# A change to a kernel

A Trainium2 kernel in raw Bass. Each change is traced through the code before it is run; then its result is given, and at the end why.

## The inputs

From the reference program:

~~~python
D_MODEL = 1024
BATCH = 1
SEQ = 512
DEPTH = 1
GRID_W = 64
CTX_LEN = 256
MIX_WIDTH = D_MODEL
HG_WIDTH = MIX_WIDTH // 2
HG_HEADS = 4
HG_KDIM = 128
HG_KEYS = HG_HEADS * HG_KDIM
HG_VDIM = HG_WIDTH // HG_HEADS
SC_WIDTH = MIX_WIDTH - HG_WIDTH
CONV_W = 3
CHUNK = 32
N_EXPERTS = 16
EC_CAPACITY = 2
EXPERT_DFF = 2 * D_MODEL
N_MOD = 6
EPS = 1e-6
IN_COLS = 3 * HG_KEYS + 2 * HG_WIDTH + 3 * SC_WIDTH
PLE_DIM = 256
NSA_HEADS = 8
NSA_GROUPS = 2
NSA_HPG = NSA_HEADS // NSA_GROUPS
HEAD_DIM = 64
CMP_LEN = 32
CMP_STRIDE = 16
CMP_HIDDEN = 256
SEL_LEN = 64
SEL_TOP = 16
WINDOW = 512
Q_BLOCK = 128
FORCE_SCORE = 1e4
CONV_CH = 512
CONV_WIDTH = 31
D_FF = 2816
FFN_CONV_WIDTH = 3
NEG = -1e30
NSA_Q = NSA_HEADS * HEAD_DIM
NSA_KV = 3 * 2 * NSA_GROUPS * HEAD_DIM
NSA_GATE = 3 * NSA_HEADS
CONV_IN = 2 * CONV_CH
MERGE = 2 * D_MODEL
N_IN = NSA_Q + NSA_KV + NSA_GATE + CONV_IN + MERGE
_drawn_inputs = setup_inputs
def setup_inputs(seed=0):
    out = dict(first_inputs(seed))
    for name, value in second_inputs(seed + 1).items():
        if name != "x":
            out[name + "_2"] = value
    return out
def setup_inputs(seed=0):
    import zlib
    import numpy as np
    out = dict(_drawn_inputs(seed))
    spreads = {}
    factors = {'ctx': 7.592,
     'c_ctx': 8.0,
     'norm_mix': 4.583,
     'norm_ffn': 7.118,
     'hg_norm': 8.0,
     'g_mix_2': 2.791,
     'cmp_pos_k_2': 24.063,
     'cmp_pos_v_2': 22.939,
     'conv_b_2': 4.027,
     'conv_ln_g_2': 2.899,
     'conv_ln_b_2': 8.0,
     'b_conv_out_2': 4.956,
     'ffn_conv_b_2': 4.112,
     'g_ple_2': 27.463}
    for name, (base, spread) in spreads.items():
        noise = np.random.default_rng([zlib.crc32(name.encode()), seed]).standard_normal(out[name].shape)
        drawn = base * np.exp(spread * noise) if base else spread * noise
        out[name] = jnp.asarray(drawn.astype(out[name].dtype))
    for name, factor in factors.items():
        out[name] = (out[name] * factor).astype(out[name].dtype)
    return out
~~~

## The kernel

This version passes the check below. Parts that the changes do not touch are left out, as marked.

~~~python
from contextlib import ExitStack
import concourse.bass as bass
from concourse import mybir
F32 = mybir.dt.float32
F32R = mybir.dt.float32r
I32 = mybir.dt.int32
ALU = mybir.AluOpType
ACT = mybir.ActivationFunctionType
AX = mybir.AxisListType
P = 128
T = 512
D = 1024
# ... lines 13 to 17 left out
SEMS = (
    "hi", "lo_v", "pe_gla",
    "pe_pre", "pe_ada", "pe_proj", "pe_scores", "pe_scan", "pe_inter", "pe_fill", "pe_mix", "pe_route", "pe_gather",
    "pe_half", "pe_up", "pe_down", "pe_comb", "pe_sq", "pe_z", "pe_cmp", "pe_att", "pe_val", "pe_mrg", "pe_ffn", "pe_ple", "pe_fin",
    "consts", "stage0", "cp0", "acc", "a_pre", "v_pre", "adatmp", "adaR", "adaT", "uh", "hx", "ul_v",
    "a_proj", "v_proj", "a_gla", "v_gla", "state", "a_fill", "v_fill", "g_y",
    "a_mix", "v_mix", "xt", "sq", "sqs", "wsq", "a_route", "v_route", "pe_back", "xt_back", "v_gather", "a_up", "v_up", "hT", "ys",
# ... lines 25 to 33 left out
def build_program(nc, I, out):
    ctx = ExitStack()
    with ctx:
        s = {n: ctx.enter_context(nc.semaphore("s_" + n)) for n in DMA_SEMS + SEMS}
        at, bank_of, count = {}, {}, {}
        def up(ins, name, *key):
            ins.then_inc(s[name], 1)
            count[name] = at[(name, *key)] = at[name] = count.get(name, 0) + 1
        def so_far(name):
            return count.get(name, 0)
        def val(name, *key):
            return at.get((name, *key) if key else name, 1) if counting else at[(name, *key) if key else name]
        NW = 53120
        M = 24832
        def lay(name, at_, n, kind):
            if at_ == 0:
                with nc.sbuf_tensor(name, [P, n], kind) as piece:
                    return piece
            with nc.sbuf_tensor(f"below_{name}", [P, at_], F32), nc.sbuf_tensor(name, [P, n], kind) as piece:
# ... lines 53 to 177 left out
        last, ssq, red = small[:, 118:122], small[:, 122:138], small[:, 138:142]
# ... lines 179 to 306 left out
        ZF, VI, ZB, QC, GC, GATEC, VC_, GATEB, WO = range(9)
# ... lines 308 to 372 left out
        def sync(sp):
# ... lines 374 to 421 left out
            sp.wait_ge(s["v_gla"], val("v_gla", "gates", 1))
# ... lines 423 to 503 left out
        def moe_used(n):
# ... lines 505 to 507 left out
            return ("pe_down", p, r - 8) if r >= 8 else ("pe_up", p, r // 4, r % 4)
# ... lines 509 to 524 left out
        def tensor(pe):
            turn = {"order": list(range(8)), "i": 0}
# ... lines 527 to 530 left out
            def take(key, *reader):
                b = turn["order"][turn["i"] % len(turn["order"])]
                turn["i"] += 1
                after(b)
                free[b], bank_of[key] = reader, b
                return banks[b]
            def claim(b, key, *reader):
                after(b)
                free[b], bank_of[key] = reader, b
                return banks[b]
            def hold(key, *reader):
                o = take(key, *reader)
                i_ = turn["i"] % len(turn["order"])
                turn["order"] = [x_ for x_ in turn["order"][i_:] + turn["order"][:i_] if x_ != bank_of[key]]
                turn["i"] = 0
                return o
            def let_go(key):
                i_ = turn["i"] % len(turn["order"])
                turn["order"] = turn["order"][i_:] + turn["order"][:i_] + [bank_of[key]]
                turn["i"] = 0
# ... lines 551 to 556 left out
            def three(o, wh, wl, xh, xl, first, last):
                pe.matmul(o, wh, xh, start=first, stop=False)
                pe.matmul(o, wl, xh, start=False, stop=False)
                return pe.matmul(o, wh, xl, start=False, stop=last)
            def three_of_four(os_, ws, xs, first, last):
# ... lines 562 to 566 left out
                for o, w in zip(os_, wh):
                    ins = pe.matmul(o, w, xl, start=False, stop=last)
# ... lines 569 to 595 left out
            def ada_columns(q, a, *bs):
                key = ("ada", q)
                if a == SCALE:
                    claim(bs[0], key, "adatmp", q) if bs else take(key, "adatmp", q)
# ... lines 600 to 608 left out
            def ada_turned(q, *bs):
                o = claim(bs[0], ("adaT", q), "adaT", q) if bs else take(("adaT", q), "adaT", q)
# ... lines 611 to 632 left out
            turn["order"] = [4, 5, 6, 7]
# ... lines 634 to 675 left out
            turn["order"], turn["i"] = [0, 1, 2, 3], 0
# ... lines 677 to 682 left out
            turn["order"], turn["i"] = [4, 5, 6, 7], 0
            for t in range(4):
                o = take(("vtok", t), "a_proj", "vtok", t)
                up(project_tokens(o, VI, t, UH, UL), "pe_proj", "vtok", t)
                if t == 0:
                    pe.wait_ge(s["rows"], 16 * len(rows1))
                    o = claim(0, ("pt2",), "v_pre", "pt2")
# ... lines 690 to 711 left out
            def ada_rows():
                pe.wait_ge(s["consts"], val("consts", "ones256"))
                pe.wait_ge(s["acc"], val("acc", 31))
                for b in range(2):
                    o = claim(b, ("adaR", b), "adaR", b)
# ... lines 717 to 720 left out
            def ada_rest():
                o = claim(3, ("adaR",), "adaT", "rest")
# ... lines 723 to 729 left out
            def conv(which, j):
                c, reader = VC_, ("v_fill", "u", j)
                o = take(("cv", which, j), *reader)
                up(project(o[:, :], c, j, UH, UL), "pe_fill", which, j)
            def conv_half(which, j, half):
                c, reader = (GATEB, ("v_fill", "yb", j)) if which == "b" else (GATEC, ("a_fill", "c", j))
                if half == 0:
                    claim(6, ("cv", which, j), *reader)
# ... lines 738 to 740 left out
            def gla(d):
                K = gK[d]
                pe.wait_ge(s["v_gla"], val("v_gla", "gates", d))
# ... lines 744 to 792 left out
                turn["order"], turn["i"] = [4, 5, 7], 0
# ... lines 794 to 798 left out
                turn["order"], turn["i"] = [4, 5, 6, 7], 0
# ... lines 800 to 818 left out
            def square_sum(g, *reader):
                o = take(("st", g), *reader)
# ... lines 821 to 824 left out
            turn["order"] = [0, 1, 2, 3]
# ... lines 826 to 837 left out
            turn["order"] = list(range(8))
# ... lines 839 to 870 left out
            route_sums(6)
            let_go(("st", 1))
            spare = turn["order"].pop()
            def keep_busy(n):
                for _ in range(n):
                    pe.matmul(banks[spare][:, 0:256], ident, ones256, start=True, stop=True)
            def token_rows(t, half, js=range(4)):
                if js[0] == 0:
                    take(("h2", t, half), "a_route", "h2", t, half)
                o = banks[bank_of["h2", t, half]]
                for j in js:
                    ins = pe.transpose(o[:, 128 * j:128 * j + 128], XT[:, 4 * half + j, 128 * t:128 * t + 128], ident)
                if js[-1] == 3:
                    up(ins, "pe_route", "h2", t, half)
            o = take(("aff",), "v_route", "affl")
            pe.wait_ge(s["v_route"], val("v_route", "lg"))
            for t in range(4):
                ins = pe.matmul(o[:, 64 * t:64 * t + 64], sums[:, 128 * t:128 * t + 128], fold2, start=True, stop=True)
            up(ins, "pe_route", "aff")
            token_rows(0, 0)
            token_rows(0, 1)
            keep_busy(4)
            o = take(("affT",), "v_route", "rep", 0)
            pe.wait_ge(s["v_route"], val("v_route", "affn"))
            for t in range(4):
                ins = pe.transpose(o[0:16, 128 * t:128 * t + 128], aff[:, t, :], ident)
            up(ins, "pe_route", "affT")
            keep_busy(10)
            for r in range(2, 8):
                t, half = divmod(r, 2)
                for step, js in (("max", (0, 1)), ("rep", (2, 3))):
                    pe.wait_ge(s["v_route"], val("v_route", step, r))
                    token_rows(t, half, js)
                    if (r, step) != (7, "rep"):
                        keep_busy(1)
            o = take(("left",), "v_route", "hitT")
            pe.wait_ge(s["v_route"], val("v_route", "rep", 7))
            for t in range(4):
                ins = pe.transpose(o[:, 16 * t:16 * t + 16], wk[0][:, 128 * t:128 * t + 128], ident[0:16, 0:16])
            up(ins, "pe_route", "left")
            o = take(("place",), "v_route", "slotT")
            pe.wait_ge(s["v_route"], val("v_route", "hitT"))
            pe.matmul(o[:, 0:64], earlier, flat(slotT), start=True, stop=False, skip_group_check=True)
            for b in range(1, 4):
                ins = pe.matmul(o[:, 16 * b:64], ones256[:, 0:128], flat(slotT)[:, 0:64 - 16 * b], start=False, stop=b == 3,
                                skip_group_check=True)
            up(ins, "pe_route", "place")
            keep_busy(2)
            def gather(p, k):
                i = p % 2
                o = take(("xs", p, k), "v_gather", "xs", p, k)[:, 0:128]
                pe.wait_ge(s["v_gather"], val("v_gather", "sp", p, *(() if p else ("first",))))
                for t in range(4):
                    if p == 0 and t == 2:
                        pe.wait_ge(s["v_gather"], val("v_gather", "sp", p))
                    pe.wait_ge(s["a_route"], val("a_route", "h2", t, k // 4))
                    ins = pe.matmul(o, H2[:, t, 256 * (k // 2) + k % 2:256 * (k // 2) + 256:2], Sp[i][:, t, :],
                                    start=t == 0, stop=t == 3)
                up(ins, "pe_gather", "xs", p, k)
            def gates(p):
                i = p % 2
                o = take(("sgT", p), "v_gather", "sgT", p)
                pe.wait_ge(s["v_gather"], val("v_gather", "sg", p))
                up(turn_blocks(o, [Sg[:, t, :] for t in range(4)]), "pe_gather", "sgT", p)
            def combine(p, d):
                o = take(("cb", p, d), "xt", "moe", p, d)
                if p == 7 and d > 3:
                    pe.wait_ge(s["v_fin1"], val("v_fin1", "ys"))
                else:
                    pe.wait_ge(s["ys"], val("ys", p, 1 if p < 7 else 0 if d else "first"))
                pe.wait_ge(s["v_gather"], val("v_gather", "sgT", p))
                up(pe.matmul(o[:, :], ys[:, 128 * d:128 * d + 128], SgT[p % 2], start=True, stop=True), "pe_comb", p, d)
            def landed_block(n):
                if n == 15:
                    pe.wait_ge(s["mx"], 16)
                    return lambda c: once_x[:, c:c + 512]
                if n == 7:
                    pe.wait_ge(s["my"], 32)
                    return lambda c: once_y[:, c:c + 512] if c < 3072 else once_z[:, c - 3072:c - 2560]
                i = SLOT_OF[n]
# ... lines 951 to 974 stand in the diff
                up(turn_blocks(o, [ab[:, 512 * fc + 128 * j:512 * fc + 128 * j + 128] for j in range(4)]), "pe_up", "h", p, fc)
            def turn_back(j):
                o = take(("back", j), "xt_back", j)
                pe.wait_ge(s["v_route"], val("v_route", "rootd"))
                for t in range(4):
                    ins = pe.matmul(o[:, 128 * t:128 * t + 128], H2[:, t, 128 * j:128 * j + 128], rootd[:, t, :],
                                    start=True, stop=True)
                up(ins, "pe_back", j)
            def ple_turned(j):
                o = take(("pt", j), "a_ple", "pt", j)
                pe.wait_ge(s["ptok"], 16)
                up(turn_blocks(o, [ptok[:, t, 128 * j:128 * j + 128] for t in range(4)]), "pe_ple", "pt", j)
            def ple_product(n):
                t, h = divmod(n, 2)
                o = take(("e", n), "a_ple", "e", n)
                pe.wait_ge(s["wple"], 16)
                pe.wait_ge(s["a_ple"], val("a_ple", "pt", 1))
                for k in range(2):
                    ins = pe.matmul(o[:, :], ptokT[:, k, 128 * t:128 * t + 128], ple[:, k, 512 * h:512 * h + 512],
                                    start=k == 0, stop=k == 1)
                up(ins, "pe_ple", "e", n)
            turn["order"], turn["i"] = [6, 7, 4, 5], 0
# ... lines 997 to 1008 stand in the diff
                        gather(p, 2 * k + 2)
                        gather(p, 2 * k + 3)
                    else:
                        expert_up(p, 0, k, (gates, p))
                turn["order"], turn["i"] = [0, 1, 2, 3], 0
                for k in range(4):
                    if p < 7 and 0 < k < 3:
                        expert_up(p, 1, k, (gather, p + 1, 2 * k - 2))
                        gather(p + 1, 2 * k - 1)
                    else:
                        expert_up(p, 1, k)
                    if p == 5:
                        ple_product(k)
# ... lines 1022 to 1027 stand in the diff
                        gather(p + 1, k)
                o = [claim(4 + f, ("y", p, f), *(("v_fin1", "ys") if p == 7 and f else ("ys", p, f))) for f in range(2)]
                for k in range(4):
                    ws = [landed_block(24 * p + 16 + 2 * k + e) for e in range(2)]
                    pe.wait_ge(s["hT"], val("hT", p, k))
                    for r in range(4):
                        for f in range(2):
                            for e in range(2):
                                if p == 7 and f == 0 and (k, r) in ((2, 2), (3, 2), (3, 3)):
                                    pe.wait_ge(s[f"{'mg' if k == 2 else 'mh' if r == 2 else 'mq'}{e}"], 16)
                                ins = pe.matmul(o[f][64 * e:64 * e + 64, :], hT[:, 4 * k + r, 64 * e:64 * e + 64],
# ... lines 1039 to 1045 stand in the diff
                        gather(p + 1, k_)
                    if p == 4 and k < 2:
                        ple_turned(k)
                    if p == 5:
                        ple_product(4 + k)
                    if p == 1:
                        turn_back(2 * k)
# ... lines 1053 to 1060 stand in the diff
                pe.wait_ge(s["sqs"], val("sqs", 2, 7))
                pe.matmul(st2[0:32, :], ones256[:, 0:32], wsum2, start=True, stop=True)
                up(pe.matmul(st2[32:64, :], onesD[:, 0:32], sum2, start=True, stop=True), "pe_sq", 2, 7, 0)
            def u2_ready(gen, k):
                pe.wait_ge(s["u2h"], val("u2h", gen, k))
                pe.wait_ge(s["u2l_v"], val("u2l_v", gen, k))
            def four(c, os_, gen, xh, xl, between=()):
                wh, wl = tiles(c, 8)
                for k in range(8):
                    weights(c, k, 8)
                    if gen:
                        u2_ready(gen, k)
                    else:
                        pe.wait_ge(s["v_mrg"], val("v_mrg", "ml", k))
                    zs = [slice(128 * j, 128 * j + 128) for j in range(4)]
                    ins = three_of_four([o[:, :] for o in os_], ([wh[:, k, z] for z in zs], [wl[:, k, z] for z in zs]),
                                        (xh[:, k, :], xl[:, k, :]), k == 0, k == 7)
                    if k == 2:
                        for f_, *arg in between:
                            f_(*arg)
                return ins
            for d in range(3):
                combine(7, d)
            cg = [claim(2 + j, ("cg2", j), "v_z", "cgm", j) for j in range(4)]
            wh, wl = tiles(CG, 8)
            cols4 = [slice(128 * j, 128 * j + 128) for j in range(4)]
            for k in range(8):
                pe.wait_ge(s["hi"], val("hi", CG, k // 2 if k else "first"))
                pe.wait_ge(s["u2h"], val("u2h", 1, k))
                for j, z in enumerate(cols4):
                    pe.matmul(cg[j][:, :], wh[:, k, z], U2H[:, k, :], start=k == 0, stop=False)
                pe.wait_ge(s["lo_v"], val("lo_v", CG, k // 2 if k else "first"))
                for j, z in enumerate(cols4):
                    pe.matmul(cg[j][:, :], wl[:, k, z], U2H[:, k, :], start=False, stop=False)
                pe.wait_ge(s["u2l_v"], val("u2l_v", 1, k))
                for j, z in enumerate(cols4):
                    ins = pe.matmul(cg[j][:, :], wh[:, k, z], U2L[:, k, :], start=False, stop=k == 7)
                if k < 5:
                    combine(7, k + 3)
            up(ins, "pe_z", "cg")
            two_sums()
            for j in range(4):
                if j == 1:
                    for name, row in (("rr", 0), ("r1", 32)):
                        o = take((name,), "a_fin1", name)
                        pe.wait_ge(s["a_fin1"], val("a_fin1", "root"))
                        up(pe.matmul(o[:, :], ident[row:row + 32, row:row + 1].to_broadcast([32, P]), roots[row:row + 32, :],
                                     start=True, stop=True), "pe_z", name)
                    o = claim(6, ("rt",), "v_fin1", "rt")
                    for t in range(4):
                        ins = pe.transpose(o[:, 64 * t:64 * t + 64], roots[:, 128 * t:128 * t + 128], ident[0:64, 0:64])
                    up(ins, "pe_z", "rt")
                    turn["order"], turn["i"] = [1, 7, 2, 3, 6, 4, 5, 0], 0
                o = claim(0, ("ci", j), "v_z", "ci", j) if j == 0 else take(("ci", j), "v_z", "ci", j)
                up(project(o[:, :], CV, j, U2H, U2L), "pe_z", "ci", j)
            def columns(c, c0, m, i):
                o = take(("ct", i), "a_z", "ct", i)
                wh, wl = tiles(c, 8)
                for k in range(8):
                    weights(c, k, 8)
                    ins = three(o[0:m, :], wh[:, k, c0:c0 + m], wl[:, k, c0:c0 + m], U2H[:, k, :], U2L[:, k, :], k == 0, k == 7)
                up(ins, "pe_z", "ct", i)
            def gate_columns():
                o = take(("ct", 2), "a_z", "ct", 2)
                pe.wait_ge(s["v_z"], val("v_z", "wg"))
                for r in range(2):
                    for g in range(4):
                        ins = pe.matmul(o[32 * g:32 * g + 32, :], WG[:, 2 * g + r, :], XT[:, 2 * g + r, :],
                                        start=r == 0, stop=r == 1)
                up(ins, "pe_z", "ct", 2)
            def to_tokens(i, m):
                o = take(("tk", i), "v_z", "tk", i)
                pe.wait_ge(s["a_z"], val("a_z", "ct", i))
                for t in range(4):
                    z = slice(128 * t, 128 * t + 128)
                    if i < 2:
                        ins = pe.transpose(o[:, m * t:m * t + m], ct[i][0:m, z], ident[0:m, 0:m])
                    else:
                        ins = pe.matmul(o[:, m * t:m * t + m], ct[i][:, z], fold4, start=True, stop=True)
                up(ins, "pe_z", "tk", i)
# ... lines 1141 to 1162 left out
            for i in range(4):
# ... lines 1164 to 1168 left out
                else:
                    if i == 1:
                        turn["order"], turn["i"] = [2, 3, 4, 5, 6, 7], 0
# ... lines 1172 to 1175 left out
            def hidden_rows():
                o = claim(0, ("cm",), "a_cmp", "rows")
# ... lines 1178 to 1184 left out
            def hidden_turned():
                o = claim(1, ("cmT",), "a_cmp", "hid")
                pe.wait_ge(s["a_cmp"], val("a_cmp", "rows"))
                up(turn_blocks(o, [hrow[:, 128 * h:128 * h + 128] for h in range(2)]), "pe_cmp", "hid")
            def second_layer():
                o = claim(0, ("cmo",), "v_cmp", "vc")
# ... lines 1191 to 1199 left out
            def compressed():
                pe.wait_ge(s["v_cmp"], val("v_cmp", "kc"))
                for b in range(2):
                    o = take(("pc", 1), "v_att", "pc", 3) if b else claim(1, ("pc", 0), "v_att", "pc", 1)
# ... lines 1204 to 1214 left out
            def turned(un, g):
                Pb = scored_at(un)
                pe.wait_ge(s["g_att"], val("g_att", un, g, 3))
                for n, kts in enumerate(([0], [1], [2, 3])):
                    reader = "turned_v" if n == 1 else "turned_a"
                    o = take(("pT", un, g, n), reader, un, g, n)
# ... lines 1221 to 1232 left out
            def values(un):
# ... lines 1234 to 1240 left out
                for kt in range(4):
                    n = min(kt, 2)
                    reader = "turned_v" if n == 1 else "turned_a"
                    for g in range(2):
                        pe.wait_ge(s[reader], val(reader, un, g, n))
# ... lines 1246 to 1272 left out
            turn["order"], turn["i"] = list(range(8)), 0
# ... lines 1274 to 1321 left out
            def residual_turned(t, h):
                key, reader = ("ht", t, h), ("v_ple" if h else "a_ple", "ht", t, h)
                o = take(key, *reader) if h else claim(bank_of["dn", t], key, *reader)
# ... lines 1325 to 1344 left out
            gates = [take(("pg", t, 0), "a_ple", "pg", t, 0) for t in range(4)]
            for k in range(8):
                weights(PG, k, 8)
                u2_ready(4, k)
                for t in range(4):
                    z = slice(128 * t, 128 * t + 128)
                    ins = three(gates[t][:, :], V2H[:, k, z], V2L[:, k, z], wh[:, k, :], wl[:, k, :], k == 0, k == 7)
# ... lines 1352 to 1363 left out
        def scalar(a):
# ... lines 1365 to 1431 left out
            def ctx_gate(d):
# ... lines 1433 to 1443 left out
                a.wait_ge(s["v_proj"], val("v_proj", "last", d))
                for h in range(4):
                    up(a.activation(cB[:, h, :], cB[:, h, :], ACT.Exp, scale=-1.0, bias=last[:, h:h + 1]),
                       "a_proj", "cexp", d, h)
            def gates(d):
                K = gK[d]
                a.wait_ge(s["v_proj"], val("v_proj", "s0", 1))
                a.wait_ge(s["a_proj"], val("a_proj", "sigb" if d else "sig", 3))
                if d:
                    a.wait_ge(s["pe_scan"], val("pe_scan", 0, 14))
                else:
                    a.wait_ge(s["acc"], val("acc", 31))
                for h in range(4):
                    l_, o_, _ = gate_scalars(d, h)
                    up(a.activation(gB[:, h, :], K[:, h, :], ACT.Ln, scale=o_, bias=l_), "a_gla", "ln", d, h)
                a.wait_ge(s["v_gla"], val("v_gla", "k", d))
                if d:
                    a.wait_ge(s["pe_scores"], val("pe_scores", 0, 3))
                    a.wait_ge(s["state"], val("state", 0, 14))
                a.activation(dec, gB.rearrange("p h (n c) -> p h n c", c=32)[:, :, :, 0 if d else 31], ACT.Exp)
                up(a.activation(gE, gB, ACT.Exp, scale=-1.0), "a_gla", "e", d)
                if d:
                    a.wait_ge(s["pe_inter"], val("pe_inter", 0, 3))
                up(a.activation(gD, gB, ACT.Exp), "a_gla", "d", d)
# ... lines 1468 to 1502 left out
            gates(0)
# ... lines 1504 to 1517 left out
            gates(1)
# ... lines 1519 to 1569 left out
            for p in range(8):
                a.wait_ge(s["pe_up"], val("pe_up", p, 0, 3))
                if p:
                    a.wait_ge(s["v_up"], val("v_up", p - 1, 3))
                for fc in range(4):
                    up(a.activation(stm[:, fc, :], bank("up", p, 0, fc)[:, :], ACT.Silu), "a_up", p, fc)
# ... lines 1576 to 1580 left out
                for fc in range(5):
                    if fc < 4:
                        a.wait_ge(s["pe_up"], val("pe_up", "h", p, fc))
                        up(copy(flat(hT[:, 4 * fc:4 * fc + 4, :]), bank("hT", p, fc)[:, :]), "hT", p, fc)
                    if p == 1 and fc:
                        for j in (2 * fc - 2, 2 * fc - 1):
                            a.wait_ge(s["pe_back"], val("pe_back", j))
                            up(copy(XT[:, j, :], bank("back", j)[:, :]), "xt_back", j)
                    if p == 4 and 0 < fc < 3:
                        a.wait_ge(s["pe_ple"], val("pe_ple", "pt", fc - 1))
                        up(copy(ptokT[:, fc - 1, :], bank("pt", fc - 1)[:, :]), "a_ple", "pt", fc - 1)
                    if p == 5 and 0 < fc < 4:
                        ple_kept(3 + fc)
# ... lines 1594 to 1835 left out
        def vector(v):
# ... lines 1837 to 1922 left out
            def ctx_gate(d):
# ... lines 1924 to 1930 left out
                up(v.tensor_copy(last, cB[:, :, 0 if d else 255]), "v_proj", "last", d)
# ... lines 1932 to 1953 left out
            def gates(d):
                K = gK[d]
                v.wait_ge(s["a_gla"], val("a_gla", "ln", d, 3))
                for h in range(4):
                    _, o_, n_ = gate_scalars(d, h)
                    x_ = gB[:, h, ::-1] if d else gB[:, h, :]
                    v.tensor_tensor_scan(x_, resets, x_, 0.0, ALU.mult, ALU.add)
                    ins = v.tensor_scalar(K[:, h, :], K[:, h, :], n_, o_, ALU.mult, ALU.add)
                up(ins, "v_gla", "k", d)
                if d:
                    gated(0)
                v.wait_ge(s["a_gla"], val("a_gla", "e", d))
                up(v.tensor_tensor(gE, gE, K, ALU.mult), "v_gla", "ek", d)
                v.wait_ge(s["a_gla"], val("a_gla", "d", d))
                v.wait_ge(s["a_proj"], val("a_proj", "q", 3))
                v.tensor_tensor(gD, gD, qT, ALU.mult)
                db = dec.rearrange("p h n -> p (h n)").unsqueeze(2).to_broadcast([P, 64, 32])
                v.wait_ge(s["v_gla"], val("v_gla", "ek", d))
                up(v.tensor_tensor(K.rearrange("p h (n c) -> p (h n) c", c=32), gE.rearrange("p h (n c) -> p (h n) c", c=32),
                                   db, ALU.mult), "v_gla", "gates", d)
# ... lines 1974 to 2000 left out
            gates(0)
# ... lines 2002 to 2072 left out
            gates(1)
# ... lines 2074 to 2137 left out
            own_wait("v_route")
            up(v.tensor_reduce(red, aff, AX.X, ALU.max), "v_route", "mx")
            own_wait("v_route")
            up(v.tensor_tensor(aff, aff, rb, ALU.subtract), "v_route", "affs")
            v.wait_ge(s["a_route"], val("a_route", "affe"))
            up(v.tensor_reduce(red, aff, AX.X, ALU.add), "v_route", "sm")
            own_wait("v_route")
            up(v.reciprocal(red, red), "v_route", "rs")
            own_wait("v_route")
            up(v.tensor_tensor(aff, aff, rb, ALU.mult), "v_route", "affn")
            v.wait_ge(s["pe_route"], val("pe_route", "affT"))
            for r in range(8):
                o8 = top[:, 8 * r:8 * r + 8]
                left = wk[r % 2] if r else bank("affT")[0:16, :]
                own_wait("v_route")
                up(v.max(o8, left), "v_route", "max", r)
                own_wait("v_route")
                up(v.match_replace(out=wk[1 - r % 2], in_to_replace=o8, in_values=left, imm_value=-1.0), "v_route", "rep", r)
            v.wait_ge(s["pe_route"], val("pe_route", "left"))
            up(v.tensor_scalar(flat(slotT), bank("left")[:, 0:64], 0.0, None, ALU.is_lt), "v_route", "hitT")
            own_wait("v_route")
            v.wait_ge(s["pe_route"], val("pe_route", "place"))
            up(v.scalar_tensor_tensor(out=flat(slotT), in0=bank("place")[:, 0:64], scalar=1.0, in1=flat(slotT),
                                      op0=ALU.add, op1=ALU.mult), "v_route", "slotT")
            def gather_masks(p):
                i = p % 2
                s4 = Sp[i].rearrange("p t (e s) -> p t e s", e=2)
                io = iota1.unsqueeze(1).unsqueeze(1).to_broadcast([P, 4, 2, 64])
                sl = slotT[:, :, 2 * p:2 * p + 2].unsqueeze(3).to_broadcast([P, 4, 2, 64])
                af = aff[:, :, 2 * p:2 * p + 2].unsqueeze(3).to_broadcast([P, 4, 2, 64])
                if p > 1:
                    v.wait_ge(s["pe_gather"], val("pe_gather", "sgT", p - 2))
                else:
                    v.wait_ge(s["v_route"], val("v_route", "slotT"))
                if p:
                    up(v.tensor_tensor(s4, io, sl, ALU.is_equal), "v_gather", "sp", p)
                else:
                    up(v.tensor_tensor(s4[:, 0:2], io[:, 0:2], sl[:, 0:2], ALU.is_equal), "v_gather", "sp", p, "first")
                    up(v.tensor_tensor(s4[:, 2:4], io[:, 2:4], sl[:, 2:4], ALU.is_equal), "v_gather", "sp", p)
            def gate_mask(p):
                s4, g4 = (z.rearrange("p t (e s) -> p t e s", e=2) for z in (Sp[p % 2], Sg))
                af = aff[:, :, 2 * p:2 * p + 2].unsqueeze(3).to_broadcast([P, 4, 2, 64])
                v.wait_ge(s["v_gather"], val("v_gather", "sp", p))
                if p:
                    v.wait_ge(s["pe_gather"], val("pe_gather", "sgT", p - 1))
                up(v.tensor_tensor(g4, s4, af, ALU.mult), "v_gather", "sg", p)
            def gather(p, ks):
                if p > 1:
                    v.wait_ge(s["pe_up"], val("pe_up", p - 2, 1, 3))
                for k in ks:
                    v.wait_ge(s["pe_gather"], val("pe_gather", "xs", p, k))
                    up(v.tensor_scalar(xsT[p % 2][:, k, :], bank("xs", p, k)[:, 0:128],
                                       mperm[:, k:k + 1], mperm[:, 8 + k:9 + k], ALU.mult, ALU.add), "v_gather", "xs", p, k)
            def gates(p):
                v.wait_ge(s["pe_gather"], val("pe_gather", "sgT", p))
                if p > 1:
                    v.wait_ge(s["pe_comb"], val("pe_comb", p - 2, 7))
                up(v.tensor_copy(SgT[p % 2], bank("sgT", p)[:, :]), "v_gather", "sgT", p)
            def combine(p, ds):
                for d in ds:
                    v.wait_ge(s["pe_comb"], val("pe_comb", p, d))
                    if p == 0:
                        v.wait_ge(s["xt_back"], val("xt_back", d))
                    up(v.scalar_tensor_tensor(out=XT[:, d, :], in0=bank("cb", p, d)[:, :], scalar=adaT[:, 40 + d, 0:1],
                                              in1=XT[:, d, :], op0=ALU.mult, op1=ALU.add), "xt", "moe", p, d)
            gather_masks(0)
            gather(0, range(8))
            for t in range(4):
                ins = v.tensor_scalar(rootd[:, t, :], ident, roott[:, t:t + 1], None, ALU.mult)
            up(ins, "v_route", "rootd")
            gate_mask(0)
            gates(0)
            up(v.tensor_tensor(gain12, col["norm_final"], col["g_mix"], ALU.mult), "v_fin1", "gain")
            up(v.tensor_tensor(nfw, col["norm_final"], col["norm_final"], ALU.mult), "v_fin1", "nf2")
            own_wait("v_fin1")
            up(v.tensor_scalar(nfw, nfw, EPS, 1.0 / D, ALU.add, ALU.mult), "v_fin1", "nfw")
            for p in range(8):
                if p > 1:
                    combine(p - 1, range(8))
                if p < 7:
# ... lines 2218 to 2233 stand in the diff
                    combine(0, range(8))
                if p < 2:
                    gates(p + 1)
            def first_rest(key, z):
                v.wait_ge(s["hi"], val("hi", CG, key))
                up(v.tensor_tensor(low_part(CG)[:, z], whole(CG)[:, z], high_part(CG)[:, z].bitcast(F32), ALU.subtract),
                   "lo_v", CG, key)
            def weighted_squares(d):
                v.wait_ge(s["sq"], val("sq", 2, d, 0))
                if d == 0:
                    ins = v.tensor_scalar(wsum2, sq2[0], nfw[:, 0:1], None, ALU.mult)
                else:
                    own_wait("wsq")
                    ins = v.scalar_tensor_tensor(out=wsum2, in0=sq2[d % 2], scalar=nfw[:, d:d + 1], in1=wsum2,
                                                 op0=ALU.mult, op1=ALU.add)
                up(ins, "wsq", d)
                if d:
                    add_squares(2, d)
            def projected_rest(d):
                v.wait_ge(s["u2h"], val("u2h", 1, d))
                v.wait_ge(s["xt"], val("xt", "moe", 7, d))
                up(v.scalar_tensor_tensor(out=U2L[:, d, :], in0=XT[:, d, :], scalar=gain12[:, d:d + 1],
                                          in1=U2H[:, d, :].bitcast(F32), op0=ALU.mult, op1=ALU.subtract), "u2l_v", 1, d)
            v.wait_ge(s["pe_down"], val("pe_down", 7, 3))
            v.wait_ge(s["pe_comb"], val("pe_comb", 6, 7))
            up(v.tensor_copy(ys[:, 512:1024], bank("y", 7, 1)[:, :]), "v_fin1", "ys")
            combine(7, [0])
            first_rest("first", slice(0, 512))
            combine(7, [1])
            projected_rest(0)
            first_rest(0, slice(512, 1024))
            for d in range(1, 8):
                if d < 7:
                    combine(7, [d + 1])
                projected_rest(d)
                weighted_squares(d - 1)
                if d in (1, 3, 5):
                    v_divide(v, CG, [d // 2 + 1])
            weighted_squares(7)
            def normed(gen, d, gain, r_):
                if d > 1:
                    v.wait_ge(s["u2l_v"], val("u2l_v", gen, d - 2))
                f = FTS[gen][d % 2]
                up(v.scalar_tensor_tensor(out=f, in0=XT[:, d, :], scalar=gain[:, d:d + 1], in1=r_, op0=ALU.mult, op1=ALU.mult),
                   "v_norm", gen, d)
            def normed_rest(gen, d):
                v.wait_ge(s["u2h"], val("u2h", gen, d))
                up(v.tensor_tensor(U2L[:, d, :], FTS[gen][d % 2], U2H[:, d, :].bitcast(F32), ALU.subtract), "u2l_v", gen, d)
            v.memset(small[:, 208:272], 0.0)
            v.memset(flat(WG), 0.0)
            for r_ in RB:
                ins = v.memset(r_[:, :, :, 31:32], 0.0)
            up(ins, "v_z", "pad")
            v_divide(v, CV)
            v.wait_ge(s["pe_z"], val("pe_z", "cg"))
            v.wait_ge(s["a_fin1"], val("a_fin1", "rr"))
            for j in range(4):
                up(v.tensor_tensor(CO[:, j, :], bank("cg2", j)[:, :], rr, ALU.mult), "v_z", "cgm", j)
            cw2 = col["conv_w_2"]
            tap = [0]
            def conv_taps(n):
                for _ in range(n):
                    both, n = divmod(tap[0], 62)
                    s_, j = n // 2, 2 * both + n % 2
                    tap[0] += 1
                    if s_ == 0:
                        ins = v.tensor_scalar(CO[:, j, :], CI[:, j, :], cw2[:, 120 + j:121 + j], col["conv_b"][:, j:j + 1],
                                              ALU.mult, ALU.add)
                    else:
                        k = 4 * (30 - s_) + j
                        v.wait_ge(s["taps"], val("taps", j, s_ - 1))
                        ins = v.scalar_tensor_tensor(out=CO[:, j, s_:], in0=CI[:, j, :T - s_], scalar=cw2[:, k:k + 1],
                                                     in1=CO[:, j, s_:], op0=ALU.mult, op1=ALU.add)
                    up(ins, "taps", j, s_)
            v.wait_ge(s["pe_z"], val("pe_z", "rt"))
            up(v.tensor_copy(rt, v3(bank("rt")[:, 0:256], 4)[:, :, 0]), "v_fin1", "rt")
            own_wait("v_fin1")
            up(v.tensor_scalar(nrt, rt, -1.0, None, ALU.mult), "v_fin1", "nrt")
            for j in range(4):
                v.wait_ge(s["pe_z"], val("pe_z", "ci", j))
                up(v.tensor_tensor(CI[:, j, :], bank("ci", j)[:, :], rr, ALU.mult), "v_z", "ci", j)
                v.wait_ge(s["a_z"], val("a_z", "cg", j))
                own_wait("v_z")
                up(v.tensor_tensor(CI[:, j, :], CI[:, j, :], CO[:, j, :], ALU.mult), "v_z", "cm", j)
                own_wait("v_z")
                if j:
# ... lines 2320 to 2713 left out
def kernel(**inputs):
# ... lines 2715 to 2720 left out
    for name in _INS:
        a = _np.ascontiguousarray(inputs[name])
        arrays[f"in_{name}_dram"] = a
        aps[name] = nc.dram_tensor(f"in_{name}_dram", a.shape, _mybir.dt.from_np(a.dtype), kind="ExternalInput").ap()
    out = nc.dram_tensor("out_0_dram", (1, 512, 1024), _mybir.dt.float32, kind="ExternalOutput").ap()
# ... lines 2726 to 2728 left out
~~~

## The check

Each version is built for the chip and then run in the instruction-level simulator with its race detector on. The run must end, and the outputs must be finite and agree with the reference within bounds. A version can fail by a data race, a semaphore race, a deadlock, NaN or inf, wrong values, a read of memory that it has not written, or a refusal by the build. The simulator fills memory that was never written with NaN and refuses most reads of bytes that still belong to an earlier tile.

## Change 1, to the kernel above

~~~diff
--- before.py
+++ after.py
@@ -951,24 +951,26 @@
                 pe.wait_ge(s[f"m{i}"], 16 * FILLED[n])
                 return lambda c: moe_slot[i][:, c:c + 512]
             def expert_up(p, kind, k, *between):
-                if k == 0:
-                    for fc in range(4):
-                        reader = ("v_up", p, fc) if kind else ("a_up", p, fc)
-                        claim(4 * kind + fc, ("up", p, kind, fc), *reader)
                 ws = [landed_block(24 * p + 8 * kind + 2 * k + e) for e in range(2)]
                 for r in range(2):
                     pe.wait_ge(s["v_gather"], val("v_gather", "xs", p, 2 * k + r))
                     for fc in range(4):
+                        if k + r == 0:
+                            claim(4 * kind + fc, ("up", p, kind, fc), "v_up" if kind else "a_up", p, fc)
                         o = banks[4 * kind + fc]
                         for e in range(2):
                             ins = pe.matmul(o[64 * e:64 * e + 64, :], xsT[p % 2][:, 2 * k + r, 64 * e:64 * e + 64],
                                             ws[e](2048 * r + 512 * fc), start=k == 0 and r == 0, stop=k == 3 and r == 1)
+                        if kind == 1 and k == 3 and r == 1 and fc < 3:
+                            up(ins, "pe_up", p, "last", fc)
                     if r == 0 and p == 0:
                         up(ins, "pe_half", kind, k)
                     if r == 0:
                         for f_, *arg in between:
                             f_(*arg)
                 up(ins, "pe_up", p, kind, k)
+                if kind == 1 and k == 3:
+                    at["pe_up", p, "last", 3] = at["pe_up", p, kind, k]
             def turn_h(p, fc):
                 o = take(("hT", p, fc), "hT", p, fc)
                 pe.wait_ge(s["v_up"], val("v_up", p, fc))
@@ -997,12 +999,12 @@
             gather(0, 0)
             gather(0, 1)
             for p in range(8):
-                turn["order"], turn["i"] = [6, 7, 4, 5] if p else [4, 5, 6, 7], 0
+                turn["order"], turn["i"] = [4, 5, 6, 7], 0
                 for k in range(4):
                     if p == 1:
                         expert_up(p, 0, k)
                     elif p:
-                        expert_up(p, 0, k, (combine, p - 1, 2 * k))
+                        expert_up(p, 0, k, *(((gates, 2),) if p == 2 and k == 0 else ()), (combine, p - 1, 2 * k))
                         combine(p - 1, 2 * k + 1)
                     elif k < 3:
                         expert_up(p, 0, k)
@@ -1022,6 +1024,8 @@
                 if 1 < p < 7:
                     gates(p + 1)
                 turn_h(p, 0)
+                if p == 7:
+                    turn_h(p, 1)
                 later = {0: (5, 6), 1: (7,)} if p in (0, 5) else {}
                 if p < 7:
                     for k in range(4, 5 if later else 8):
@@ -1039,7 +1043,7 @@
                                                 ws[e](1024 * r + 512 * f), start=k + r == 0, stop=k == 3 and r == 3)
                         if r == 1 and p == 0:
                             up(ins, "pe_half", 2, k)
-                        if r == 1 and k < 3:
+                        if r == 1 and k < 3 and (p < 7 or k):
                             turn_h(p, k + 1)
                     up(ins, "pe_down", p, k)
                     for k_ in later.get(k, ()):
@@ -1053,8 +1057,8 @@
                         turn_back(2 * k + 1)
                         combine(0, 2 * k)
                         combine(0, 2 * k + 1)
-                if p < 2:
-                    gates(p + 1)
+                    if p == 0 and k == 2:
+                        gates(1)
             st2 = claim(6, ("st", 2), "a_fin1", "ln")
             turn["order"], turn["i"] = [7, 0, 1], 0
             def two_sums():
@@ -2218,16 +2222,16 @@
                     gather_masks(p + 1)
                     gate_mask(p + 1)
                     gather(p + 1, range(4))
-                    if p > 1:
-                        gates(p + 1)
-                v.wait_ge(s["pe_up"], val("pe_up", p, 1, 3))
                 if p:
                     v.wait_ge(s["pe_up"], val("pe_up", "h", p - 1, 3))
                 for fc in range(4):
+                    v.wait_ge(s["pe_up"], val("pe_up", p, "last", fc))
                     v.wait_ge(s["a_up"], val("a_up", p, fc))
                     o = ab[:, 512 * fc:512 * fc + 512].rearrange("a (k p) -> a p k", k=4)
                     up(v.tensor_tensor(o, bank("up", p, 1, fc).rearrange("a (p k) -> a p k", k=4),
                                        stm[:, fc, :].rearrange("a (p k) -> a p k", k=4), ALU.mult), "v_up", p, fc)
+                    if 1 < p < 7 and fc == 1:
+                        gates(p + 1)
                 if p < 7:
                     gather(p + 1, range(4, 8))
                 if p == 1:
~~~

### Trace

1. Hunks in order.
 a. `expert_up`: the four claims move from ahead of `landed_block` into the `fc` loop at `k + r == 0`, banks `4*kind+fc`. In kind 1, k=3, r=1, fc 0..2, `up(ins, "pe_up", p, "last", fc)` adds three increments, and key `last,3` aliases `(p,1,3)`.
 b. The kind 0 order becomes [4,5,6,7] for every p. `gates(2)` on PE moves into `expert_up(2,0,0)`.
 c. `turn_h(7,1)` moves ahead of the down loop, and `(p < 7 or k)` drops it at k=0.
 d. PE `gates(1)` moves to p=0, down k=2; the old `if p < 2` tail goes.
 e. Vector: the wait on `pe_up p,1,3` becomes a per-fc wait on `last`. `gates(p+1)` for 1<p<7 moves behind v_up fc=1.

2. Claims. Is any bank written before its claim? At k=0, r=0 the claim for fc stands directly before the matmuls on `banks[4 * kind + fc]`. The `between` calls run after the fc loop of r=0, so all four claims come first and the claims and takes keep their relative order. The reader arguments form the same tuple as before. `bank_of["up",p,kind,fc]` is set as before. Nothing is lost.

3. Increments on pe_up. Could one matmul be incremented twice, or a value be reached early? For fc<3, `ins` is the e=1 matmul of that fc. The closing `up(ins, "pe_up", p, kind, k)` takes the fc=3 one. `pe_half` is attached only at r==0. Each has one increment. The values are consecutive: if (p,1,2) is n, then last,0..2 are n+1..n+3 and (p,1,3)=n+4, which is also last,3. The Trainium skill's tensor engine page says matmuls complete in program order, so reaching n+1 means the e=0 and e=1 matmuls of fc=0 are complete, with stop set. Only PE raises this semaphore in the printed code. `val` looks up full keys, and `(p,"last",fc)` collides with neither `("h",p,fc)` nor `(p,kind,k)`. The `moe_used` return line reads `("pe_up", p, r // 4, r % 4)`, still a recorded key.

4. Vector reads while PE writes. At last,0 the vector engine reads bank 4 while PE writes 5, 6, 7. Does PE come back to bank 4? The next writer is `claim(4, ("y",p,0))`, whose `after` waits for the recorded reader v_up p,0. Bank 5 waits for v_up p,1. Banks differ, so the PSUM collision rule is met.

5. What else did the dropped `pe_up p,1,3` wait cover? The `ab` write needs the transposes of p-1 finished: `val("pe_up", "h", p - 1, 3)` remains ahead of the loop. `stm` is ordered by a_up. The later `gather(p+1, 4..7)` writes `xsT[(p+1)%2]`, behind its own wait on `pe_up p-1,1,3` for p+1>1. For p+1=1 that buffer is the other one from xsT[0]. At p=1 `combine(0)` waits for xt_back. Nothing hangs on the old wait.

6. Vector `gates(p+1)`, p=2..6. PE reaches its `gates(p+1)` after expert_up(p,1,3), before `turn_h(p,0)`. Which bank? p=2: gathers xs(3,0..3) take 0,1,2,3, so sgT takes 0, whose reader is v_gather xs 3,0; the vector engine did that before its v_up loop. p=5: ple0→0, xs0→1, xs1→2, ple1→3, xs2→0, xs3→1, ple2→2, ple3→3, sgT→0, reader xs 6,2, also already done. PE does not need v_up here, so vector's wait on sgT is satisfiable. Next turn_h0 takes 1, gathers 4,5 take 2,3, gather 6 takes 0 and waits for vector's sgT copy, which comes after v_up 1 only. No cycle. The SgT slot: `pe_comb p-1,7` was issued in kind 0 of p.

7. p=0 and `gates(1)`. Banks: xs(1,0..3) 0..3, turn_h0 0, xs4 1, turn_h1 2, xs5 3, xs6 0, turn_h2 1, xs7 2, turn_h3 3, sgT 0. Its reader is xs 1,6, done by the vector engine after v_up 0. The sg wait: `gate_mask(1)` is in vector's trip 0 and needs sgT 0, issued at p=0 kind 0 k=3. The vector engine's `gates(1)` follows its gathers 4..7. Then expert_up(1,0) claims bank 0 and waits for v_gather sgT 1. Closed by the order of both streams.

8. p=1 to p=2, the delayed `gates(2)`. The vector engine ends trip 1 with gather(2,4..7), combine(0,0..7), gates(2), the last waiting for PE sgT 2. PE gets there after claims 0..3 for up(2,0). The tail of p=1 leaves turn_back 6 in bank 0, turn_back 7 in 1, combine 6 and 7 in 2 and 3. Readers are xt_back 6,7 (scalar, fc=4) and xt moe 0,6 and 0,7, which precede vector's gates(2). xs(2,0) is done as well. Then sgT takes bank 4, reader ys 1,0. The lines for scalar's ys copies are left out, but it needs down(1), and combine(0) to be finished, both issued. PE passes, and the vector engine is released before combine(1).
 Bank cycle in p=2: sgT 4, cb0 5, cb1 6, cb2 7, cb3 4 (reader sgT 2, done by vector ahead of combine(1)), cb4 5, cb5 6, cb6 7, cb7 4. The kind 1 claims wait for moe 1,7 / 4 / 5 / 6, which open vector trip 2. Good.

9. Does the moved sgT still protect Sp and Sg? `gather_masks(3)` overwrites Sp[1] after sgT 1, issued after xs(1,7). `gather_masks(4)` waits for sgT 2, after all of xs(2,·). For masks 5 and up, sgT p-2 comes before xs(p-2,4..7), but the vector engine itself waited for those in an earlier trip. Sg: `gate_mask(2)` waits for sgT 1, `gate_mask(3)` for sgT 2 in p=2 k=0, which PE issues without needing mask 3. SgT[0] at gates(2): waits for pe_comb 0,7.

10. Order [4,5,6,7] for p≥3: combine(p-1,0) takes 4 and waits for ys p-1,0. Its own operand already needs ys p-1,1 from scalar. cb1 takes 5, cb2 and cb3 take 6 and 7, whose readers are v_up p-1,2/3, done. d=4..7 take 4..7 again behind moe d=0..3. Vector drains combine first. p=1 has no takes there.

11. p=7: turn_h 0 and 1 take banks 0 and 1 (readers a_up 7,0 and 7,1) and wait for v_up 7,0/1, which need only last,0/1. Then k=1 and k=2 give turn_h 2 and 3, so each is issued once. The hT overwrite by scalar follows `pe_up h,7,1`, behind down(6) in PE order. The down loop waits for hT 7,k; turn_h(7,2) is issued in k=1, before k=2. Afterwards banks 0..3 carry hT 0..3 as before.

12. Python: in `tensor`, `gates` is rebound to a list only near the end, after all calls; `*(...)` followed by a positional tuple is legal. New operands: none.

13. Forecast: no fault was found. The riskiest new access is vector reading bank 4 at `last,0` while PE still works, closed by in-order matmul completion and by the y claim on v_up. The riskiest wait is gates(2), closed by vector's combine(0) preceding it. The version is expected to pass.

Verdict before the run: it passes the check (chance of passing: 90 in 100).

### Result

The version passed the check. It also gave the right result on a Trainium2 chip.

## Why change 1 passed

A near version deadlocked:

~~~text
DeadlockException: Deadlock detected!
simulate(): machine quiescent with 8 timeline(s) still parked — deadlock:
  Core 0: PE waits for DVE, DVE waits for PE.
  Core 0: PE is stuck at I-8460 (EventSemaphore, just before kernel.py:942): s_v_gather (Sem207) is 33 and must be >= 34. DVE I-3152 (TensorCopy, kernel.py:2199) would add 1, but DVE is stuck at it; 55 more instructions would add to it.
  Core 0: DVE is stuck at I-3152 (TensorCopy, kernel.py:2199): s_pe_comb (Sem167) is 7 and must be >= 8. PE I-8461 (Matmult, kernel.py:942) would add 1, but comes 1 instruction after I-8460, where PE is stuck; 56 more instructions would add to it.
[cut]
~~~

From that version to this one:

~~~diff
--- before.py
+++ after.py
@@ -1005,5 +1005,5 @@
                         expert_up(p, 0, k)
                     elif p:
-                        expert_up(p, 0, k, (combine, p - 1, 2 * k))
+                        expert_up(p, 0, k, *(((gates, 2),) if p == 2 and k == 0 else ()), (combine, p - 1, 2 * k))
                         combine(p - 1, 2 * k + 1)
                     elif k < 3:
@@ -1058,6 +1058,6 @@
                         combine(0, 2 * k)
                         combine(0, 2 * k + 1)
-                    if p < 2 and k == 2:
-                        gates(p + 1)
+                    if p == 0 and k == 2:
+                        gates(1)
             st2 = claim(6, ("st", 2), "a_fin1", "ln")
             turn["order"], turn["i"] = [7, 0, 1], 0
@@ -2236,9 +2236,7 @@
                     gather(p + 1, range(4, 8))
                 if p == 1:
-                    combine(0, range(6))
+                    combine(0, range(8))
                 if p < 2:
                     gates(p + 1)
-                if p == 1:
-                    combine(0, range(6, 8))
             def first_rest(key, z):
                 v.wait_ge(s["hi"], val("hi", CG, key))
~~~

The easiest place to break was the transposed gate for pair 2, since the vector engine's `gates(2)` waits for `pe_comb` of (0,7) before its copy. PE must therefore issue `combine(0, 7)` without needing that copy. `*(((gates, 2),) if p == 2 and k == 0 else ())` puts sgT 2 after all of `combine(0, ...)`, in bank 4, and on the vector engine `combine(0, range(8))` precedes `gates(p + 1)`.

The near version issued sgT 2 at the end of p=1, k=2. Recounted with order [0,1,2,3], it takes bank 0, the `turn_back` pair for k=3 takes 1 and 2, `combine(0, 6)` takes 3 and `combine(0, 7)` takes 0 again. Its `take` then waits for the reader sgT 2.

The message fits exactly. The printed vector increments bring `v_gather` to 33 after the eight xs copies of pair 2, so 34 is the sgT 2 copy (I-3152). That copy needs `pe_comb` 8, which is (0,7), and PE's matmul I-8461 for it stands behind I-8460. The rule comes from the code's bank rotation and waits, confirmed by the message.

The early read at `last` rests on matmuls completing in program order, as the Trainium skill's tensor engine page states.

The trace in hindsight. The forecast was right. Step 8 decided it: it places sgT 2 in bank 4 after `combine(0, 6)` and `combine(0, 7)` (banks 2 and 3) and notes that the vector engine's combines of pair 0 precede its `gates(2)`. Step 9 names the `pe_comb` wait on (0,7). Recounted, the bank lists of steps 6, 7, 8, 10 and 11 and the `pe_up` values of step 3 hold, with one exception. The list after "Next" in step 6 fits p=2, 3, 4 and 6, but not p=5: there `later` leaves only gather 4 ahead of the down loop, so `turn_h` 1 takes bank 3 and gather 5 takes bank 0. The conclusion stands, since that take waits for the same sgT copy, which needs v_up 1 only. Step 8 leans on left-out scalar lines for the ys copies, and the waits inside `after` are also left out. The simulator pass settles those doubts for the simulator, and the chip run gave the right result.

To carry over. When a take from a rotating set of PSUM banks is moved earlier, recount the banks up to the take that wraps onto it, and check that the reader being waited for does not itself wait for the work issued after that wrapping take.
